# A change to a kernel

A Trainium2 kernel in Tile for eight cores. Each change is traced through the code before it is run; then its result is given, and at the end why.

## The inputs

From the reference program:

~~~python
D_MODEL = 1024
BATCH = 1
SEQ = 1024
DEPTH = 4
N_MIXERS = 3
BLOCK_Q = 128
EPS = 1e-6
GLA_HEADS = 4
GLA_KEY_DIM = D_MODEL // 2
GLA_VAL_DIM = D_MODEL
GLA_DK = GLA_KEY_DIM // GLA_HEADS
GLA_DV = GLA_VAL_DIM // GLA_HEADS
GLA_GATE_RANK = 16
GLA_GATE_NORMALIZER = 16.0
GLA_CHUNK = 64
GLA_IN = 2 * GLA_KEY_DIM + 2 * GLA_VAL_DIM + GLA_GATE_RANK
MLA_HEADS = 16
MLA_Q_RANK = 256
MLA_KV_RANK = 128
MLA_NOPE = 128
MLA_ROPE = 64
MLA_V = 128
MLA_WIDTH = MLA_HEADS * MLA_V
MLA_IN = MLA_Q_RANK + MLA_KV_RANK + MLA_ROPE + MLA_WIDTH
ROPE_THETA = 10000.0
SB_HEADS = 16
SB_HEAD_DIM = 64
SB_WIDTH = SB_HEADS * SB_HEAD_DIM
SB_IN = 4 * SB_WIDTH
N_GLA_LAYERS = (DEPTH + 2) // 3
N_MLA_LAYERS = (DEPTH + 1) // 3
N_SB_LAYERS = DEPTH // 3
kernel_name = "interleaved_gla_mla_stickbreaking_trunk"
_drawn_inputs = setup_float32
def setup_float32(seed: int = 0) -> dict:
    key = jax.random.key(0)
    ks = jax.random.split(key, 20)
    def w(k, shape, fan_in):
        return jax.random.normal(k, shape, jnp.float32) * (fan_in ** -0.5)
    def gain(k, shape):
        return 1.0 + 0.01 * jax.random.normal(k, shape, jnp.float32)
    nA, nB, nC = N_GLA_LAYERS, N_MLA_LAYERS, N_SB_LAYERS
    return {
        "x": jax.random.normal(ks[0], (BATCH, SEQ, D_MODEL), jnp.float32),
        "norm_g": gain(ks[1], (DEPTH, D_MODEL)),
        "final_g": gain(ks[2], (D_MODEL,)),
        "gla_w_in": w(ks[3], (nA, D_MODEL, GLA_IN), D_MODEL),
        "gla_w_gate2": w(ks[4], (nA, GLA_GATE_RANK, GLA_KEY_DIM), GLA_GATE_RANK),
        "gla_b_gate": 0.1 * jax.random.normal(ks[5], (nA, GLA_KEY_DIM), jnp.float32),
        "gla_norm_g": gain(ks[6], (nA, GLA_DV)),
        "gla_w_out": w(ks[7], (nA, GLA_VAL_DIM, D_MODEL), GLA_VAL_DIM),
        "mla_w_in": w(ks[8], (nB, D_MODEL, MLA_IN), D_MODEL),
        "mla_q_norm_g": gain(ks[9], (nB, MLA_Q_RANK)),
        "mla_kv_norm_g": gain(ks[10], (nB, MLA_KV_RANK)),
        "mla_w_uq": w(ks[11], (nB, MLA_Q_RANK, MLA_HEADS * (MLA_NOPE + MLA_ROPE)), MLA_Q_RANK),
        "mla_w_ukv": w(ks[12], (nB, MLA_KV_RANK, MLA_HEADS * (MLA_NOPE + MLA_V)), MLA_KV_RANK),
        "mla_w_out": w(ks[13], (nB, MLA_WIDTH, D_MODEL), MLA_WIDTH),
        "sb_w_in": w(ks[14], (nC, D_MODEL, SB_IN), D_MODEL),
        "sb_w_out": w(ks[15], (nC, SB_WIDTH, D_MODEL), SB_WIDTH),
    }
def setup_float32(seed=0):
    import zlib
    import numpy as np
    out = dict(_drawn_inputs(seed))
    spreads = {}
    factors = {'norm_g': 2.99,
     'final_g': 5.568,
     'gla_norm_g': 6.571,
     'mla_q_norm_g': 8.0,
     'mla_kv_norm_g': 8.0}
    for name, (base, spread) in spreads.items():
        noise = np.random.default_rng([zlib.crc32(name.encode()), seed]).standard_normal(out[name].shape)
        drawn = base * np.exp(spread * noise) if base else spread * noise
        out[name] = __import__('jax').numpy.asarray(drawn.astype(out[name].dtype))
    for name, factor in factors.items():
        out[name] = (out[name] * factor).astype(out[name].dtype)
    return out
def setup_inputs():
    return {k: jnp.asarray(v).astype(jnp.bfloat16) for k, v in setup_float32(0).items()}
~~~

## The kernel

This version passes the check below. Parts that the changes do not touch are left out, as marked.

~~~python
import contextlib
import numpy as np
import ml_dtypes
import concourse.bass as bass
from concourse import mybir
from concourse.libnrt import PhysicalAddress, get_dma_mask_from_physical
from concourse.replica_groups import logical_to_physical_core_id
DT = mybir.dt.bfloat16
H = mybir.dt.float16
F32 = mybir.dt.float32
AF = mybir.ActivationFunctionType
ALU = mybir.AluOpType
AX = mybir.AxisListType
G8 = [list(range(8))]
MESH = ("core_a", "core_b", "hbm")
EPS = 1e-6
# ... lines 17 to 52 left out
class K:
    pass
# ... lines 55 to 64 left out
def _build(tc, nc, ins, out, wp, ap, kp):
# ... lines 66 to 70 left out
    pid = nc.sync.partition_id()
    cur = K()
    @contextlib.contextmanager
    def banks(n1, n2, ns=0):
        with tc.psum_pool(name="ps", bufs=1, reuse_waits="tile") as pp:
            cur.pp, cur.n1, cur.n2, cur.ns = pp, n1, n2, ns
            yield
    def b1(shape, dt=F32):
        return cur.pp.tile(shape, dt, name="b1", tag="b1", bufs=cur.n1)
# ... lines 80 to 94 left out
    ident, _, m1, cm, mla_neg, sb_neg, ntri, nones, mend = (cst[:, 128 * i:128 * i + 128] for i in range(9))
    m2 = cst[:, 1152:1160]
    ident16, hident, xident, oident = (cst16[:, 128 * i:128 * i + 128] for i in range(4))
# ... lines 98 to 112 left out
    gB = [None] * 5
    def load_gain(i):
        src = ins["norm_g"][i:i + 1, :] if i < 4 else ins["final_g"][:].unsqueeze(0)
        t = wp.tile([128, 1024], DT, name="gain", tag="gain", bufs=2)
        (nc.sync.dma_start if i == 0 else wload)(out=t[:], in_=src.to_broadcast([128, 1024]))
        gB[i] = t
    def s2(i, shape, dt=DT):
        return kp.tile(shape, dt, name=f"s2_{i}", tag=f"s2_{i}", bufs=1)
    g0row = wp.tile([128, 1024], DT, name="gain", tag="gain", bufs=2)[0:1, :]
# ... lines 122 to 133 left out
        w.part = [None] * 4
# ... lines 135 to 144 left out
    def load_gla_out(w, j, tag_out):
        w.out = wp.tile([128, 8, 1024], DT, name="gla_out", tag=tag_out)
# ... lines 147 to 149 left out
    def load_mla():
        w = K()
        win = ins["mla_w_in"][0].rearrange("(k p) n -> p k n", p=128)
        w.lat = wp.tile([128, 8, 512], DT, name="mla_lat", tag="mla_lat")
        for k in range(0, 8, 2):
            wload(out=w.lat[:, k:k + 2, 0:448], in_=win[:, k:k + 2, 0:448])
        w.uq = wp.tile([128, 2, 384], DT, name="mla_uq")
        wload(out=w.uq[:], in_=ins["mla_w_uq"][0].rearrange("(k p) n -> p k n", p=128))
        w.ukv = wp.tile([128, 512], DT, name="mla_ukv")
# ... lines 159 to 161 left out
        w.tok = wp.tile([128, 128], H, name="tabtok")
        nc.sync.dma_start(out=w.tok[:], in_=d_tok[bass.ds(pid * 128, 128), :])
        w.tab = wp.tile([128, 2048], H, name="tabt")
        wload(out=w.tab[:], in_=d_tabt[:, :])
        w.g = []
        for i in range(2):
            t = wp.tile([128, 8, 1024], DT, name=f"mla_g{i}", tag=f"slotC{i}")
# ... lines 169 to 172 left out
            w.g.append(t)
        w.out = []
        wo = ins["mla_w_out"][0].rearrange("(k p) n -> p k n", p=128)
        for i in range(8):
            t = wp.tile([128, 2, 1024], DT, name=f"mla_out{i}", tag=f"slotD{i}")
            for k in range(2):
                wload(out=t[:, k], in_=wo[:, 2 * i + k])
            w.out.append(t)
        return w
    def mla_swaps(w):
        nc.gpsimd.tensor_copy(w.lat[:, :, 448:480], w.lat[:, :, 416:448])
        nc.gpsimd.tensor_copy(w.lat[:, :, 480:512], w.lat[:, :, 384:416])
        w.qr = wp.tile([128, 2, 128], DT, name="mla_qr")
        w.qs = wp.tile([128, 2, 128], DT, name="mla_qs")
        for h in range(2):
            o = 192 * h + 128
            nc.gpsimd.tensor_copy(w.qr[:, :, 64 * h:64 * h + 64], w.uq[:, :, o:o + 64])
            nc.gpsimd.tensor_copy(w.qs[:, :, 64 * h:64 * h + 32], w.uq[:, :, o + 32:o + 64])
            nc.gpsimd.tensor_copy(w.qs[:, :, 64 * h + 32:64 * h + 64], w.uq[:, :, o:o + 32])
    sbw = ins["sb_w_in"][0].rearrange("(k p) n -> p k n", p=128)
    def load_sb_qkv(w):
        def cols(dst, lo, n):
            st = 1024 // n
            for k in range(0, 8, st):
                wload(out=dst[:, k:k + st], in_=sbw[:, k:k + st, lo:lo + n])
        w.k = wp.tile([128, 8, 1024], DT, name="sb_k", tag="gla_w2")
        cols(w.k, 1024, 1024)
        w.q = wp.tile([128, 8, 1024], DT, name="sb_q", tag="gla_w3")
        cols(w.q, 0, 1024)
        w.v = []
        for i in range(2):
            w.v.append(wp.tile([128, 8, 512], DT, name=f"sb_v{i}", tag=f"gla_w{i}"))
            cols(w.v[i], 2048 + 512 * i, 512)
    def load_sb_g(w):
        w.g = wp.tile([128, 8, 1024], DT, name="sb_g", tag="slotC0")
        for k in range(8):
            wload(out=w.g[:, k], in_=sbw[:, k, 3072:4096])
    def load_sb_out(w):
        w.out = wp.tile([128, 8, 1024], DT, name="sb_out", tag="slotB")
# ... lines 212 to 214 left out
    wg0 = K()
    load_gla(0, wg0)
    load_gla_out(wg0, 0, "slotB")
    cfg.depth = 3
    load_gain(1)
    wm = load_mla()
    ws = K()
# ... lines 222 to 230 stand in the diff
    def warm(n):
        p = b1([128, 512])
# ... lines 233 to 244 stand in the diff
            if gain is None:
                gain = self.gb[:, sl]
            if add is not None:
                nc.vector.tensor_tensor(out=x[:, sl], in0=x[:, sl], in1=add, op=ALU.add)
# ... lines 249 to 281 stand in the diff
            m = min(4, n - c)
            pt = b1([128, m, 128], H)
            for i in range(m):
                nc.tensor.transpose(pt[:, i], src[:, 128 * (c + i):128 * (c + i) + 128], ident16)
            if c % 8 == 0:
# ... lines 287 to 355 stand in the diff
        cq = s2(0, [128, 4, 128], F32)
        em = s2(1, [128, 4, 128], F32)
        ep = s2(2, [128, 4, 128], F32)
        pkv = [b1([128, 2, 256]) for _ in range(2)]
        for h in range(4):
            nc.tensor.matmul(pkv[h // 2][:, h % 2], kdec[:, 128 * h:128 * h + 128], v[:, 256 * h:256 * h + 256],
# ... lines 362 to 370 stand in the diff
        pkT, pqT = b1([128, 4, 128]), b1([128, 4, 128])
        for i, p in ((1, pkT), (0, pqT)):
            for h in range(4):
                for k in range(8):
                    nc.tensor.matmul(p[:, h], w.part[i][:, k, 128 * h:128 * h + 128], hT[:, k],
                                     start=k == 0, stop=k == 7)
        kf = s2(16, [128, 4, 128], F32)
        nc.vector.tensor_tensor(out=kf[:], in0=pkT[:], in1=em[:], op=ALU.mult)
        khi = s2(0, [128, 2, 4, 128])
        klo = s2(17, [128, 2, 4, 128])
        nc.scalar.copy(khi[:, 0], kf[:])
        kx = s2(12, [128, 2, 4, 64], H)
# ... lines 383 to 389 stand in the diff
            for e in range(2):
                sl = slice(64 * e, 64 * e + 64)
                nc.vector.scalar_tensor_tensor(out=snd2[:, r, sl], in0=snd2[:, r - 1, sl],
                                               scalar=rcv[:, r - 1, 64:65], in1=rcvb[:, r - 1, sl],
                                               op0=ALU.mult, op1=ALU.add)
            if r == 4:
                nc.vector.scalar_tensor_tensor(out=qf[:], in0=pqT[:], scalar=128.0 ** -0.5, in1=ep[:],
                                               op0=ALU.mult, op1=ALU.mult)
# ... lines 398 to 406 stand in the diff
                                in0=qf[:].rearrange("p h (e t) -> p h e t", e=2),
# ... lines 408 to 431 stand in the diff
                sl = slice(64 * e, 64 * e + 64)
                trip = [(khi, khi), (klo, khi), (khi, klo)]
                for i, (ka, qa) in enumerate(trip):
                    nc.tensor.matmul(pat[sl, h, sl], ka[:, 0, h, sl], qa[:, 1, h, sl], start=i == 0, stop=i == 2)
        for h in range(4):
            nc.tensor.matmul(pat[0:64, h, 64:128], kx[:, 0, h], kx[:, 1, h], start=True, stop=True)
        nc.scalar.copy(at[0:64, :, 64:128], pat[0:64, :, 64:128])
        for e in range(2):
# ... lines 440 to 446 stand in the diff
            nc.tensor.matmul(p, at[:, h], v[:, 256 * h:256 * h + 256], start=True, stop=False)
            nc.tensor.matmul(p, qt[:, h], sin[:, 2 * h:2 * h + 2].rearrange("p a b -> p (a b)"),
                             start=False, stop=True)
        gssq = kp.tile([128, 4], F32, name="gssq", tag="gssq")
        junk = kp.tile([128, 256], DT, name="gjunk", tag="gjunk", bufs=1)
# ... lines 452 to 486 stand in the diff
            for k in range(8):
                nc.tensor.matmul(pg[:, i], wgt[:, k, 128 * (c + i):128 * (c + i) + 128], hT[:, k],
                                 start=k == 0, stop=k == 7)
        th = s2(11 + (c // 4) % 2, [128, 4, 128], H)
        nc.scalar.activation(th[:], pg[:], AF.Tanh, scale=0.5)
        def end():
# ... lines 493 to 506 stand in the diff
        ssq = kp.tile([128, 2], F32, name="lssq", tag="lssq")
        sgT = [s2(15 + i, [128, 8, 128], H) for i in range(2)]
        pga = b1([128, 4, 128])
        def gate_a(m):
            for k in range(8):
                nc.tensor.matmul(pga[:, m], w.g[0][:, k, 128 * m:128 * m + 128], hT[:, k], start=k == 0, stop=k == 7)
        def lat_T(a):
            pt = b2([128, 2, 128], H)
            for i in range(2):
                o = 256 * a + 128 * i
                nc.tensor.transpose(pt[:, i], lat[:, o:o + 128], ident16)
            if a:
                nc.scalar.copy(lsnd[:, 2:4], pt[:])
            else:
# ... lines 521 to 534 stand in the diff
        lat_T(1)
        gate_a(1)
# ... lines 537 to 548 stand in the diff
        g_end = gate_T(hT, w.g[0], 4, sgT[0][:, 4:8])
        lt = latT[:].rearrange("p k r t -> p k (r t)")
        qn = [s2(h, [128, 1024], H) for h in range(2)]
        kn = [s2(2 + h, [128, 1024], H) for h in range(2)]
        qr = [s2(4, [128, 1024], H), s2(17, [128, 1024], H)]
# ... lines 554 to 557 left out
        def kproj(h):
# ... lines 559 to 562 left out
            nc.scalar.copy(kn[h][:], p[:])
        def vproj(c):
            p = b2([128, 4, 256])
            for i in range(4):
                nc.tensor.matmul(p[:, i].rearrange("p (h x) -> p h x", h=2),
                                 lt[:, 2, 512 * c + 128 * i:512 * c + 128 * i + 128], wv, start=True, stop=True)
            if c:
                nc.vector.tensor_copy(vv[c][:], p[:])
            else:
                nc.scalar.copy(vv[c][:], p[:])
        def qproj(h):
# ... lines 574 to 578 left out
            nc.scalar.mul(qn[h][:], p[:], 192.0 ** -0.5)
        def qrope(c):
# ... lines 581 to 583 left out
            for dst, wt, off in ((ta, w.qr, 0), (tb, w.qs, 1024)):
                p = b1([128, 512])
                for k in range(2):
                    nc.tensor.matmul(p[:], wt[:, k], lt[:, k, sl], start=k == 0, stop=k == 1)
                nc.vector.tensor_tensor(out=dst[:], in0=p[:], in1=w.tab[:, off + 512 * c:off + 512 * c + 512], op=ALU.mult)
            for h in range(2):
                hs = slice(64 * h, 64 * h + 64)
                nc.vector.tensor_tensor(out=qr[h][hs, sl], in0=ta[hs], in1=tb[hs], op=ALU.add)
        kproj(0)
        vproj(1)
        kproj(1)
        g_end()
        load_sb_g(ws)
        qrope(1)
        qproj(0)
        rec, osnds = [], []
        for h in range(2):
            osnds.append(s2(9 + 2 * h, [128, 8, 128], H))
            rec.append(s2(10 + 2 * h, [128, 8, 128], H))
        units = [(h, i) for h in range(2) for i in (7, 3, 6, 2, 5, 1, 4, 0)]
        NU = len(units)
        st = [K() for _ in units]
# ... lines 606 to 615 left out
        def rowmax(u):
            nk = 128 * (units[u][1] + 1)
            st[u].nb = kp.tile([128, 1], F32, name="nb", tag="nb", bufs=4)
            nc.vector.tensor_reduce(st[u].nb[:], st[u].ps[:, 0:nk], axis=AX.X, op=ALU.max, negate=True)
        def expu(u):
# ... lines 621 to 623 left out
            ls = st[u].ls = kp.tile([128, 1], F32, name="ls", tag="ls", bufs=4)
            nc.scalar.activation(st[u].pe[:, 0:nk], st[u].ps[:, 0:nk], AF.Exp, bias=st[u].nb[:], accum_out=ls[:])
        def diag(u):
            rc = kp.tile([128, 1], F32, name="rc", tag="rc", bufs=4)
            nc.vector.reciprocal(rc[:], st[u].ls[:])
            st[u].dg = kp.tile([128, 128], H, name="dg", tag="dg", bufs=4)
            nc.vector.tensor_scalar(st[u].dg[:], hident, rc[:], None, op0=ALU.mult)
        def ptrans(u):
            i = units[u][1]
            st[u].pt = []
            for c in range(0, i + 1, 4):
                m = min(4, i + 1 - c)
                p = b1([128, 4, 128])
                for jj in range(m):
                    nc.tensor.matmul(p[:, jj], st[u].pe[:, 128 * (c + jj):128 * (c + jj) + 128], st[u].dg[:],
                                     start=True, stop=True)
                st[u].pt.append((c, m, p))
            st[u].ptt = s2(7 + u % 2, [128, 8, 128], H)
            for c, m, p in st[u].pt:
                if c == 0:
                    nc.scalar.copy(st[u].ptt[:, c:c + m], p[:, 0:m])
                else:
                    nc.vector.tensor_copy(st[u].ptt[:, c:c + m], p[:, 0:m])
        def pv(u):
            h, i = units[u]
            pot = b1([128, 128])
# ... lines 650 to 652 left out
            if i >= 4:
                nc.scalar.copy(osnds[h][:, i], pot[:])
            else:
                nc.vector.tensor_copy(osnds[h][:, i], pot[:])
            if i == 0:
                with tc.collective(replica_groups=G8, shared_outs=[rec[h][:]], sems=1) as cc:
                    n = cc.remote_dma_broadcast_einops(rec[h][:], osnds[h][:], remote_sem=cc.sems[0],
                                                       rearrange="R p S t -> S p R t")
                    cc.wait_inc(cc.sems[0], n, acquire=[rec[h][:]])
        def gated(h):
            for i in range(2):
                nc.vector.tensor_tensor(out=rec[h][:, 4 * i:4 * i + 4], in0=rec[h][:, 4 * i:4 * i + 4],
                                        in1=sgT[i][:].rearrange("p (r h) t -> p r h t", h=2)[:, :, h], op=ALU.mult)
        def gate_1(m):
            pg = b1([128, 128])
            for k in range(8):
                nc.tensor.matmul(pg[:], w.g[1][:, k, 128 * m:128 * m + 128], hT[:, k], start=k == 0, stop=k == 7)
            th = kp.tile([128, 128], H, name="th1", tag="th1")
            def end():
                nc.scalar.activation(th[:], pg[:], AF.Tanh, scale=0.5)
                nc.vector.scalar_tensor_tensor(out=sgT[1][:, m], in0=th[:], scalar=1.0, in1=pg[:],
                                               op0=ALU.add, op1=ALU.mult)
# ... lines 675 to 678 left out
        vproj(0)
# ... lines 680 to 682 left out
        for u in range(NU + 2):
# ... lines 684 to 696 left out
            if 0 <= u - 2 < NU:
                pv(u - 2)
# ... lines 699 to 702 left out
                g_end()
        gated(0)
        return rec, gated
    def mla_out(w, rec, gated, gb):
        load_sb_out(ws)
# ... lines 708 to 735 stand in the diff
                nc.tensor.matmul(p[:], hT[:, k], w.v[c][:, k], start=k == 0, stop=k == 7)
            if ks[-1] == 7:
                nc.vector.tensor_copy(vsnd[:, 4 * c:4 * c + 4], p[:].rearrange("p (a b) -> p a b", a=4))
        pvg = b2([128, 2, 512])
        vproj(0, range(8), pvg[:, 0])
        kT, qT = rk[:].rearrange("p r t -> p (r t)"), rq[:].rearrange("p r t -> p (r t)")
        vv = rv
        sgT = s2(15, [128, 8, 128], H)
        sps = [[None] * 8 for _ in range(2)]
        acc = [[None] * 8 for _ in range(2)]
        for h in range(2):
            groups = [(0, 1), (2, 3, 4), (5, 6, 7)]
            for gi, g in enumerate(groups):
                n = sum(1024 - 128 * j for j in g)
                t = wp.tile([128, n], H, name=f"sp{h}{gi}", tag=f"slotD{4 + 2 * h + gi}") if gi < 2 else s2(h, [128, n], H)
# ... lines 751 to 754 left out
            for gi, g in enumerate([(0, 1), (2, 3, 4, 5, 6)]):
                n = sum(896 - 128 * j for j in g)
                t = wp.tile([128, n], H, name=f"acc{h}{gi}", tag=f"slotD{2 * h + gi}")
# ... lines 758 to 764 left out
        def scores(j, c, e, stop):
            pss = [b1([128, 512]) for _ in range(2)]
# ... lines 767 to 776 left out
        def gate_mm(m):
            if not pga:
                pga.append(b1([128, 512]))
            for k in range(8):
                nc.tensor.matmul(pga[0][:, 128 * m:128 * m + 128], w.g[:, k, 128 * m:128 * m + 128], hT[:, k],
                                 start=k == 0, stop=k == 7)
        fill = [lambda i=i: vproj(1, range(2 * i, 2 * i + 2), pvg[:, 1]) for i in range(4)]
        fill += [lambda m=m: gate_mm(m) for m in range(4)]
        for j in range(7, -1, -1):
            lo = 128 * j
            if j == 3:
                exchange(rv, vsnd)
                load_gla(1, wg1)
            for c, e in chunks(j):
                pss = scores(j, c, e, True)
                if fill:
                    fill.pop(0)()
                for h in range(2):
                    nc.scalar.activation(sps[h][j][:, c - lo:e - lo], pss[h][:, 0:e - c], AF.Softplus)
            if j < 7:
                for h in range(2):
                    nc.gpsimd.tensor_copy(acc[h][j][:, 0:128], sps[h][j + 1][:, 0:128])
                    if j < 6:
                        nc.vector.tensor_tensor(out=acc[h][j][:, 128:], in0=sps[h][j + 1][:, 128:],
                                                in1=acc[h][j + 1], op=ALU.add)
# ... lines 802 to 804 left out
        th = s2(12, [128, 4, 128], H)
# ... lines 806 to 820 left out
        def o_evac(c):
            nc.vector.tensor_scalar(osnd[:, 4 * c:4 * c + 4],
                                    pot[:, 512 * c:512 * c + 512].rearrange("p (a b) -> p a b", a=4),
                                    0.5, None, op0=ALU.mult)
        queue = [full_scores(*p) for p in pairs[:AHEAD]]
        for u, (j, c, e) in enumerate(pairs):
            pss = queue.pop(0)
# ... lines 828 to 830 left out
            if u == 0:
                nc.scalar.activation(th[:].rearrange("p a b -> p (a b)"), pga[0][:], AF.Tanh, scale=0.5)
                nc.vector.scalar_tensor_tensor(out=sgT[:, 0:4].rearrange("p a b -> p (a b)"),
                                               in0=th[:].rearrange("p a b -> p (a b)"), scalar=1.0, in1=pga[0][:],
                                               op0=ALU.add, op1=ALU.mult)
            if u + AHEAD < len(pairs):
                queue.append(full_scores(*pairs[u + AHEAD]))
# ... lines 838 to 844 left out
        with tc.collective(replica_groups=G8, shared_outs=[orcv[:]], sems=1) as cc:
            n = cc.remote_dma_broadcast_einops(orcv[:], osnd[:], remote_sem=cc.sems[0], rearrange="R p S t -> S p R t")
            cc.wait_inc(cc.sems[0], n, acquire=[orcv[:]])
        gate_T(hT, w.g, 4, sgT[:, 4:8])()
        warm(6)
# ... lines 850 to 870 stand in the diff
    with banks(8, 0):
        nm = mla_out(wm, rec, gated, gB[2])
    load_gain(4)
# ... lines 874 to 900 stand in the diff
~~~

## The check

Each version is built for the chip and then run in the instruction-level simulator with its race detector on. The run must end, and the outputs must be finite and agree with the reference within bounds. A version can fail by a data race, a semaphore race, a deadlock, NaN or inf, wrong values, a read of memory that it has not written, or a refusal by the build. The simulator fills memory that was never written with NaN and refuses most reads of bytes that still belong to an earlier tile. Tile gives a tile its slot at its first write; tiles of one tag take their slots in the order in which the code first writes them, while other ready work may be reordered; a deadlock over slots is found when the kernel is built. The race detector takes semaphore waits and drains, with what follows from them, as order. Queue order serves between TensorE's matmuls and transposes, except in the row-tile case below; on another engine it does not order a compute instruction's write after an earlier compute instruction's read, whatever the distance. It also counts as data races, when nothing orders them, two engines on one PSUM bank and 32-partition quadrant, reads included; two matmuls from different row tiles of one tiling mode into one bank and quadrant; and two Pool instructions in which different Q7 cores both read or both write the same 16 partitions, the cores being counted from each operand's start partition. A wait on an engine's compute instruction covers its earlier compute instructions. Most reads of SBUF or PSUM bytes last written under another tensor's name are refused, padding included.

## Change 1, to the kernel above

~~~diff
--- before.py
+++ after.py
@@ -222,9 +222,9 @@
     nhalf = ap.tile([128, 4], F32, name="nhalf")
     nc.vector.memset(nhalf[:], -0.5)
     SPL = [(0, 512), (512, 256), (768, 256)]
-    def rstd_of(ssq, n, width):
+    def rstd_of(ssq, n, width, eps=EPS):
         ms = kp.tile([128, n], F32, name="ms", tag="ms", bufs=4)
-        nc.vector.tensor_scalar(ms[:], ssq, 1.0 / width, EPS, op0=ALU.mult, op1=ALU.add)
+        nc.vector.tensor_scalar(ms[:], ssq, 1.0 / width, eps, op0=ALU.mult, op1=ALU.add)
         r = kp.tile([128, n], F32, name="rstd", tag="rstd", bufs=4)
         nc.gpsimd.tensor_tensor(out=r[:], in0=ms[:], in1=nhalf[:, 0:n], op=ALU.pow)
         return r
@@ -233,12 +233,14 @@
         for i in range(n):
             nc.tensor.matmul(p[:], ident16, cst16[:], start=i == 0, stop=i == n - 1)
     class Norm:
-        def __init__(self, gb):
+        def __init__(self, gb, slot=None):
             self.gb = gb
             self.ssq = kp.tile([128, 3], F32, name="ssq", tag="ssq")
             self.xg = kp.tile([128, 1024], H, name="xg", tag="xg", bufs=1)
             self.junk = kp.tile([128, 512], DT, name="junk", tag="junk", bufs=1)
             self.part = kp.tile([128, 1], F32, name="part", tag="part")
+            if slot is not None:
+                self.raw = s2(slot, [128, 8, 128], H)
         def piece(self, i, add, gain=None):
             o, n = SPL[i]
             sl = slice(o, o + n)
@@ -249,33 +251,50 @@
                 src = x[:, sl]
             else:
                 src = xb[:, sl]
-            nc.scalar.activation(self.junk[:, 0:n], src, AF.Square, accum_out=self.ssq[:, i:i + 1])
-            if i == 2:
-                nc.vector.scalar_tensor_tensor(out=self.part[:], in0=self.ssq[:, 0:1], scalar=1024.0 * EPS,
-                                               in1=self.ssq[:, 1:2], op0=ALU.add, op1=ALU.add)
+            nc.scalar.activation(self.junk[:, 0:n], src, AF.Square, scale=1.0 / 512, accum_out=self.ssq[:, i:i + 1])
             nc.vector.scalar_tensor_tensor(out=self.xg[:, sl], in0=src, scalar=0.0625, in1=gain,
                                            op0=ALU.mult, op1=ALU.mult)
+            if i == 2:
+                nc.vector.scalar_tensor_tensor(out=self.part[:], in0=self.ssq[:, 0:1], scalar=EPS / 256,
+                                               in1=self.ssq[:, 1:2], op0=ALU.add, op1=ALU.add)
+        def tr(self, i):
+            o, n = SPL[i]
+            c, m = o // 128, n // 128
+            pt = b1([128, m, 128], H)
+            for k in range(m):
+                nc.tensor.transpose(pt[:, k], self.xg[:, 128 * (c + k):128 * (c + k) + 128], ident16)
+            if i == 0:
+                nc.scalar.copy(self.raw[:, c:c + m], pt[:])
+            else:
+                nc.vector.tensor_copy(self.raw[:, c:c + m], pt[:])
+        def pieces(self, adds, gains=(None,) * 3):
+            self.piece(0, adds[0], gains[0])
+            self.piece(1, adds[1], gains[1])
+            if self.raw is not None:
+                self.tr(0)
+            self.piece(2, adds[2], gains[2])
+            if self.raw is not None:
+                self.tr(1)
+            self.rstd()
+        raw = None
         def rstd(self):
-            ms = kp.tile([128, 1], F32, name="ms", tag="ms", bufs=4)
-            nc.vector.tensor_tensor(out=ms[:], in0=self.ssq[:, 2:3], in1=self.part[:], op=ALU.add)
-            r = kp.tile([128, 1], F32, name="rstd", tag="rstd", bufs=4)
-            nc.gpsimd.tensor_tensor(out=r[:], in0=ms[:], in1=nhalf[:, 0:1], op=ALU.pow)
-            return r
-        def hT(self, n=6):
-            r = self.rstd()
-            warm(n)
-            dg = kp.tile([128, 128], H, name="ndg", tag="dg", bufs=4)
-            nc.vector.tensor_scalar(dg[:], xident, r[:], None, op0=ALU.mult)
+            self.ms = kp.tile([128, 1], F32, name="ms", tag="ms", bufs=4)
+            nc.vector.tensor_tensor(out=self.ms[:], in0=self.ssq[:, 2:3], in1=self.part[:], op=ALU.add)
+            self.r = kp.tile([128, 1], F32, name="nrstd", tag="nrstd")
+            nc.gpsimd.tensor_tensor(out=self.r[:], in0=self.ms[:], in1=nhalf[:, 0:1], op=ALU.pow)
+        def last(self):
+            self.tr(2)
+            self.dg = kp.tile([128, 128], H, name="ndg", tag="dg", bufs=4)
+            nc.vector.tensor_scalar(self.dg[:], ident16, self.r[:], None, op0=ALU.mult)
+        def rows(self):
+            p = b1([128, 128])
+            nc.tensor.matmul(p[:], ones[:], self.dg[:], start=True, stop=True)
+            rB = self.rB = ap.tile([128, 128], F32, name="rB", tag="rB")
+            nc.scalar.copy(rB[:], p[:])
             hT = kp.tile([128, 8, 128], H, name="hT", tag="hT")
-            for c in range(0, 8, 4):
-                pt = b1([128, 4, 128])
-                for i in range(4):
-                    nc.tensor.matmul(pt[:, i], self.xg[:, 128 * (c + i):128 * (c + i) + 128], dg[:],
-                                     start=True, stop=True)
-                if c == 0:
-                    nc.vector.tensor_copy(hT[:, c:c + 4], pt[:])
-                else:
-                    nc.scalar.copy(hT[:, c:c + 4], pt[:])
+            for c in (0, 4):
+                nc.gpsimd.tensor_tensor(out=hT[:, c:c + 4], in0=self.raw[:, c:c + 4],
+                                        in1=rB[:].unsqueeze(1).to_broadcast([128, 4, 128]), op=ALU.mult)
             return hT
     def transpose_to(dst, src, n):
         for c in range(0, n, 4):
@@ -287,69 +306,73 @@
                 nc.vector.tensor_copy(dst[:, c:c + m], pt[:])
             else:
                 nc.scalar.copy(dst[:, c:c + m], pt[:])
-    def out_proj(lhs, w, groups, gb):
+    def out_proj(lhs, w, groups, gb, slot):
         po = [b1([128, 512]) for _ in range(3)]
         last = groups[-1][-1]
         first = groups[0][0]
-        nm = Norm(gb)
+        nm = Norm(gb, slot)
         for ks in groups:
             for i, (o, n) in enumerate(SPL):
                 for k in ks:
                     nc.tensor.matmul(po[i][:, 0:n], lhs(k), w(k)[:, o:o + n], start=k == first, stop=k == last)
-        for i, (o, n) in enumerate(SPL):
-            nm.piece(i, po[i][:, 0:n])
+        nm.pieces([po[i][:, 0:n] for i, (o, n) in enumerate(SPL)])
         return nm
-    def gla(nm, w, gb, hook=None, nw=6):
+    def gla(nm, w, gb, early, slot, hook):
         alT = kp.tile([17, 128], H, name="alT", tag="alT", bufs=1)
         at = s2(14, [128, 4, 128], H)
         snd2 = s2(8, [128, 8, 128], H)
         nc.gpsimd.memset(alT[:], 1.0)
         nc.gpsimd.memset(at[64:128, :, 0:64], 0.0)
         nc.gpsimd.memset(snd2[:, 0], 0.0)
-        hT = nm.hT(nw)
+        rcv = s2(7, [128, 8, 65], F32)
+        sin = s2(9, [128, 8, 128], H)
+        coll = tc.collective(replica_groups=G8, shared_outs=[rcv[:], sin[:]], sems=2)
+        cc = coll.__enter__()
+        raw = nm.raw
+        pk = b1([128, 512])
+        def kmm(ks):
+            for k in ks:
+                nc.tensor.matmul(pk[:], raw[:, k], w.part[1][:, k], start=k == 0, stop=k == 7)
+        kmm(range(0, 6))
+        nm.last()
+        kmm(range(6, 8))
         pa = b1([16, 128])
         for k in range(8):
-            nc.tensor.matmul(pa[:], w.a[:, k], hT[:, k], start=k == 0, stop=k == 7)
-        nc.vector.tensor_copy(alT[0:16], pa[:])
-        pk = b1([128, 512])
-        for k in range(2):
-            nc.tensor.matmul(pk[:], hT[:, k], w.part[1][:, k], start=k == 0, stop=False)
+            nc.tensor.matmul(pa[:], w.a[:, k], raw[:, k], start=k == 0, stop=k == 7)
+        hT = nm.rows()
+        nc.vector.tensor_tensor(out=alT[0:16], in0=pa[:], in1=nm.rB[0:16], op=ALU.mult)
+        pv = [b1([128, 512]) for _ in range(2)]
+        v = s2(3, [128, 1024], H)
+        def vmm(c, ks):
+            for k in ks:
+                nc.tensor.matmul(pv[c][:], raw[:, k], w.part[2][:, k, 512 * c:512 * c + 512],
+                                 start=k == 0, stop=k == 7)
+            if ks[-1] == 7:
+                nc.scalar.activation(v[:, 512 * c:512 * c + 512], pv[c][:], AF.Copy, scale=nm.r[:])
+        vmm(0, range(0, 3))
         pz = b1([128, 512])
         nc.tensor.matmul(pz[:], alT[:], w.g2[:], start=True, stop=True)
         sp = s2(10, [128, 512], H)
         nc.scalar.activation(sp[:], pz[:], AF.Softplus, scale=-1.0)
-        for k in range(2, 8):
-            nc.tensor.matmul(pk[:], hT[:, k], w.part[1][:, k], start=False, stop=k == 7)
-        pv = [b1([128, 512]) for _ in range(2)]
-        v = s2(3, [128, 1024], H)
-        def vproj(c):
-            for k in range(8):
-                nc.tensor.matmul(pv[c][:], hT[:, k], w.part[2][:, k, 512 * c:512 * c + 512],
-                                 start=k == 0, stop=k == 7)
-            nc.scalar.copy(v[:, 512 * c:512 * c + 512], pv[c][:])
+        vmm(0, range(3, 7))
         pd = b1([128, 512])
-        for k in range(4):
-            nc.tensor.matmul(pv[0][:], hT[:, k], w.part[2][:, k, 0:512], start=k == 0, stop=False)
         nc.tensor.matmul(pd[:], mend, sp[:], start=True, stop=True)
         paux = b1([128, 4, 8])
         for h in range(4):
             nc.tensor.matmul(paux[:, h], sp[:, 128 * h:128 * h + 128], m2, start=True, stop=True)
-        for k in range(4, 8):
-            nc.tensor.matmul(pv[0][:], hT[:, k], w.part[2][:, k, 0:512], start=False, stop=k == 7)
         ed = s2(1, [128, 512], F32)
         nc.scalar.activation(ed[:], pd[:], AF.Exp)
         eaux = kp.tile([128, 4, 8], F32, name="eaux", tag="eaux", bufs=1)
         nc.scalar.activation(eaux[:], paux[:], AF.Exp)
         kdec = s2(11, [128, 512], H)
-        nc.vector.tensor_tensor(out=kdec[:], in0=pk[:], in1=ed[:], op=ALU.mult)
-        nc.scalar.copy(v[:, 0:512], pv[0][:])
+        nc.vector.scalar_tensor_tensor(out=kdec[:], in0=pk[:], scalar=nm.r[:], in1=ed[:], op0=ALU.mult, op1=ALU.mult)
+        vmm(0, range(7, 8))
         snd = s2(6, [128, 8, 65], F32)
-        rcv = s2(7, [128, 8, 65], F32)
         sndb, rcvb = snd.bitcast(H), rcv.bitcast(H)
         nc.vector.tensor_copy(
             snd[:, :, 64:65].rearrange("p (h e) o -> p h e o", e=2),
             eaux[:, :, 6:7].unsqueeze(2).to_broadcast([128, 4, 2, 1]))
-        vproj(1)
+        vmm(1, range(8))
         pc = b1([128, 4, 128])
         for h in range(4):
             nc.tensor.matmul(pc[:, h], sp[:, 128 * h:128 * h + 128], m1, start=True, stop=True)
@@ -362,9 +385,8 @@
                              start=True, stop=True)
         nc.vector.tensor_copy(sndb[:, 0:4, 0:128], pkv[0][:].rearrange("p h (e c) -> p (h e) c", e=2))
         nc.scalar.copy(sndb[:, 4:8, 0:128], pkv[1][:].rearrange("p h (e c) -> p (h e) c", e=2))
-        with tc.collective(replica_groups=G8, shared_outs=[rcv[:]], sems=1) as cc:
-            n = cc.remote_dma_broadcast_einops(rcv[:], snd[:], remote_sem=cc.sems[0], rearrange="R p S c -> S p R c")
-            cc.wait_inc(cc.sems[0], n, acquire=[rcv[:]])
+        n = cc.remote_dma_broadcast_einops(rcv[:], snd[:], remote_sem=cc.sems[0], rearrange="R p S c -> S p R c")
+        cc.wait_inc(cc.sems[0], n, acquire=[rcv[:]])
         nc.vector.tensor_scalar(cq[:], pc[:], 42.0, -42.0, op0=ALU.min, op1=ALU.max)
         nc.scalar.activation(em[:], cq[:], AF.Exp, scale=-1.0)
         nc.scalar.activation(ep[:], cq[:], AF.Exp)
@@ -383,7 +405,6 @@
         nc.gpsimd.tensor_tensor(out=kx[:, 0], in0=kf[:, :, 0:64],
                                 in1=eaux[:, :, 4:5].to_broadcast([128, 4, 64]), op=ALU.mult)
         nc.gpsimd.tensor_tensor(out=klo[:, 0], in0=kf[:], in1=khi[:, 0], op=ALU.subtract)
-        sin = s2(9, [128, 8, 128], H)
         qf = s2(1, [128, 4, 128], F32)
         nc.vector.tensor_copy(snd2[:, 1], rcvb[:, 0, 0:128])
         for r in range(2, 8):
@@ -398,9 +419,9 @@
                 nc.scalar.copy(khi[:, 1], qf[:])
                 nc.gpsimd.tensor_tensor(out=kx[:, 1], in0=qf[:, :, 64:128],
                                         in1=eaux[:, :, 5:6].to_broadcast([128, 4, 64]), op=ALU.mult)
-        with tc.collective(replica_groups=G8, shared_outs=[sin[:]], sems=1) as cc:
-            n = cc.remote_dma_broadcast_einops(sin[:], snd2[:], remote_sem=cc.sems[0], rearrange="R p S c -> S p R c")
-            cc.wait_inc(cc.sems[0], n, acquire=[sin[:]])
+        n = cc.remote_dma_broadcast_einops(sin[:], snd2[:], remote_sem=cc.sems[1], rearrange="R p S c -> S p R c")
+        cc.wait_inc(cc.sems[1], n, acquire=[sin[:]])
+        coll.__exit__(None, None, None)
         nc.vector.tensor_tensor(out=klo[:, 1], in0=qf[:], in1=khi[:, 1], op=ALU.subtract)
         qt = s2(15, [128, 4, 128], H)
         nc.gpsimd.tensor_tensor(out=qt[:].rearrange("p h (e t) -> p h e t", e=2),
@@ -408,24 +429,25 @@
                                 in1=eaux[:, :, 0:2].unsqueeze(3).to_broadcast([128, 4, 2, 64]), op=ALU.mult)
         sgT = s2(4, [128, 8, 128], H)
         pgs = {}
+        gates = []
         def gate(m0, n):
-            c = m0 // 4 * 4
-            if c not in pgs:
-                pgs[c] = b1([128, 4, 128])
             for m in range(m0, m0 + n):
+                c = m // 4 * 4
+                if c not in pgs:
+                    pgs[c] = b1([128, 4, 128])
                 for k in range(8):
                     nc.tensor.matmul(pgs[c][:, m - c], w.part[3][:, k, 128 * m:128 * m + 128], hT[:, k],
                                      start=k == 0, stop=k == 7)
-        def gate_act(c):
-            th = s2(5, [128, 4, 128], H) if c == 0 else s2(11, [128, 4, 128], H)
-            nc.scalar.activation(th[:], pgs[c][:], AF.Tanh, scale=0.5)
-            return th, pgs[c]
-        def gate_end(c, tp):
-            nc.vector.scalar_tensor_tensor(out=sgT[:, c:c + 4], in0=tp[0][:], scalar=1.0, in1=tp[1][:],
-                                           op0=ALU.add, op1=ALU.mult)
-        gate(0, 4)
-        g0 = gate_act(0)
-        gate(4, 2)
+                if m - c == 3:
+                    th = s2(5, [128, 4, 128], H) if c == 0 else s2(11, [128, 4, 128], H)
+                    nc.scalar.activation(th[:], pgs[c][:], AF.Tanh, scale=0.5)
+                    gates.append((c, th, pgs[c]))
+        def gate_ends():
+            while gates:
+                c, th, p = gates.pop(0)
+                nc.vector.scalar_tensor_tensor(out=sgT[:, c:c + 4], in0=th[:], scalar=1.0, in1=p[:],
+                                               op0=ALU.add, op1=ALU.mult)
+        gate(0, early)
         pat = b1([128, 4, 128])
         for h in range(4):
             for e in range(2):
@@ -440,7 +462,8 @@
             sl = slice(64 * e, 64 * e + 64)
             nc.vector.tensor_tensor(out=at[sl, :, sl], in0=pat[sl, :, sl],
                                     in1=cm[sl, sl].unsqueeze(1).to_broadcast([64, 4, 64]), op=ALU.mult)
-        gate(6, 2)
+        done = max(early + 1, 2)
+        gate(early, done - early)
         po = [b1([128, 2, 256]) for _ in range(2)]
         for h in range(4):
             p = po[h // 2][:, h % 2]
@@ -452,35 +475,38 @@
         og = s2(2, [128, 1024], H)
         ogT = kp.tile([128, 8, 128], H, name="ogT", tag="hT")
         rs = []
-        gate_end(0, g0)
-        g4 = gate_act(4)
         def og_of(b):
             nc.vector.scalar_tensor_tensor(out=og[:, 512 * b:512 * b + 512].rearrange("p (a c) -> p a c", a=2),
                                            in0=po[b][:], scalar=0.0625,
                                            in1=w.gn[:].unsqueeze(1).to_broadcast([128, 2, 256]),
                                            op0=ALU.mult, op1=ALU.mult)
-        for b in range(2):
+        def squares(b):
             for h in (2 * b, 2 * b + 1):
                 nc.scalar.activation(junk[:], po[b][:, h % 2], AF.Square, accum_out=gssq[:, h:h + 1])
+        dgs = []
+        def diags(b):
+            for h in (0, 1):
+                dg = kp.tile([128, 128], H, name="odg", tag="dg", bufs=4)
+                nc.vector.tensor_scalar(dg[:], oident, rs[b][:, h:h + 1], None, op0=ALU.mult)
+                dgs.append(dg)
+        squares(0)
         og_of(1)
         rs.append(rstd_of(gssq[:, 0:2], 2, 256.0))
+        squares(1)
         og_of(0)
         rs.append(rstd_of(gssq[:, 2:4], 2, 256.0))
-        gate_end(4, g4)
-        dgs = []
-        for h in range(4):
-            dg = kp.tile([128, 128], H, name="odg", tag="dg", bufs=4)
-            nc.vector.tensor_scalar(dg[:], oident, rs[h // 2][:, h % 2:h % 2 + 1], None, op0=ALU.mult)
-            dgs.append(dg)
-        if hook:
-            hook()
-        warm(4)
+        hook()
+        gate(done, 8 - done)
+        diags(0)
+        diags(1)
+        gate_ends()
+        warm(3)
         pts = [b1([128, 4, 128]) for _ in range(2)]
         for k in range(8):
             nc.tensor.matmul(pts[k // 4][:, k % 4], og[:, 128 * k:128 * k + 128], dgs[k // 2][:], start=True, stop=True)
         for b in range(2):
             nc.vector.tensor_tensor(out=ogT[:, 4 * b:4 * b + 4], in0=pts[b][:], in1=sgT[:, 4 * b:4 * b + 4], op=ALU.mult)
-        return out_proj(lambda k: ogT[:, k], lambda k: w.out[:, k], [list(range(8))], gb)
+        return out_proj(lambda k: ogT[:, k], lambda k: w.out[:, k], [list(range(8))], gb, slot)
     def gate_T(hT, wgt, c, dst):
         pg = b1([128, 4, 128])
         for i in range(4):
@@ -493,14 +519,24 @@
             nc.vector.scalar_tensor_tensor(out=dst, in0=th[:], scalar=1.0, in1=pg[:], op0=ALU.add, op1=ALU.mult)
         return end
     def mla(nm, w):
-        hT = nm.hT()
-        latT = wp.tile([128, 4, 8, 128], H, name="latT", tag="slotB")
+        latT = wp.tile([128, 4, 8, 128], H, name="latT", tag="gla_w1")
+        coll = tc.collective(replica_groups=G8, shared_outs=[latT[:]], sems=2)
+        cc = coll.__enter__()
+        load_sb_qkv(ws)
         lat = kp.tile([128, 512], H, name="lat", tag="s2_7", bufs=1)
         lsnd = kp.tile([128, 4, 128], H, name="lsnd", tag="s2_8", bufs=1)
         plA, plB = b1([128, 256]), b1([128, 256])
-        for p, o in ((plA, 256), (plB, 0)):
-            for k in range(8):
-                nc.tensor.matmul(p[:], hT[:, k], w.lat[:, k, o:o + 256], start=k == 0, stop=k == 7)
+        def lmm(p, o, ks):
+            for k in ks:
+                nc.tensor.matmul(p[:], nm.raw[:, k], w.lat[:, k, o:o + 256], start=k == 0, stop=k == 7)
+        lmm(plA, 256, range(0, 6))
+        lmm(plB, 0, range(0, 2))
+        nm.last()
+        lmm(plA, 256, range(6, 8))
+        lmm(plB, 0, range(2, 8))
+        epx = kp.tile([128, 1], F32, name="epx", tag="epx")
+        nc.vector.tensor_scalar(epx[:], nm.ms[:], EPS, None, op0=ALU.mult)
+        hT = nm.rows()
         junk = kp.tile([128, 256], DT, name="gjunk", tag="gjunk", bufs=1)
         t1 = kp.tile([128, 64], F32, name="t1", tag="t1", bufs=1)
         t2 = kp.tile([128, 64], F32, name="t2", tag="t2", bufs=1)
@@ -521,14 +557,15 @@
                 nc.vector.tensor_copy(lsnd[:, 0:2], pt[:])
         nc.scalar.activation(junk[:, 0:128], plA[:, 0:128], AF.Square, accum_out=ssq[:, 1:2])
         nc.scalar.activation(junk[:], plB[:], AF.Square, accum_out=ssq[:, 0:1])
-        rA = rstd_of(ssq[:, 1:2], 1, 128.0)
-        nc.vector.tensor_tensor(out=t1[:], in0=plA[:, 128:192], in1=w.tok[:, 0:64], op=ALU.mult)
-        nc.vector.tensor_tensor(out=t2[:], in0=plA[:, 192:256], in1=w.tok[:, 64:128], op=ALU.mult)
+        rA = rstd_of(ssq[:, 1:2], 1, 128.0, epx[:])
+        for t, o in ((t1, 0), (t2, 64)):
+            nc.vector.scalar_tensor_tensor(out=t[:], in0=plA[:, 128 + o:192 + o], scalar=nm.r[:], in1=w.tok[:, o:o + 64],
+                                           op0=ALU.mult, op1=ALU.mult)
         for i in range(2):
             nc.vector.tensor_tensor(out=lat[:, 384 + 64 * i:448 + 64 * i], in0=t1[:], in1=t2[:], op=ALU.add)
         nc.vector.scalar_tensor_tensor(out=lat[:, 256:384], in0=plA[:, 0:128], scalar=rA[:], in1=w.gkv[:],
                                        op0=ALU.mult, op1=ALU.mult)
-        rB = rstd_of(ssq[:, 0:1], 1, 256.0)
+        rB = rstd_of(ssq[:, 0:1], 1, 256.0, epx[:])
         nc.vector.scalar_tensor_tensor(out=lat[:, 0:256], in0=plB[:], scalar=rB[:], in1=w.gq[:],
                                        op0=ALU.mult, op1=ALU.mult)
         gate_a(0)
@@ -537,12 +574,12 @@
         gate_a(2)
         lat_T(0)
         gate_a(3)
-        with tc.collective(replica_groups=G8, shared_outs=[latT[:]], sems=2) as cc:
-            for i in (1, 0):
-                n = cc.remote_dma_broadcast_einops(latT[:, 2 * i:2 * i + 2], lsnd[:, 2 * i:2 * i + 2],
-                                                   remote_sem=cc.sems[i], repeat="R p k t -> S p k R t")
-            for i in (1, 0):
-                cc.wait_inc(cc.sems[i], n, acquire=[latT[:, 2 * i:2 * i + 2]])
+        for i in (1, 0):
+            n = cc.remote_dma_broadcast_einops(latT[:, 2 * i:2 * i + 2], lsnd[:, 2 * i:2 * i + 2],
+                                               remote_sem=cc.sems[i], repeat="R p k t -> S p k R t")
+        for i in (1, 0):
+            cc.wait_inc(cc.sems[i], n, acquire=[latT[:, 2 * i:2 * i + 2]])
+        coll.__exit__(None, None, None)
         th = s2(11, [128, 4, 128], H)
         nc.scalar.activation(th[:], pga[:], AF.Tanh, scale=0.5)
         nc.vector.scalar_tensor_tensor(out=sgT[0][:, 0:4], in0=th[:], scalar=1.0, in1=pga[:], op0=ALU.add, op1=ALU.mult)
@@ -708,28 +745,45 @@
         load_gla_out(wg1, 1, "slotC1")
         gated(1)
         ks = [2 * r + h for h in range(2) for r in range(8)]
-        return out_proj(lambda k: rec[k % 2][:, k // 2], lambda k: w.out[k // 2][:, k % 2], [ks[:8], ks[8:]], gb)
+        return out_proj(lambda k: rec[k % 2][:, k // 2], lambda k: w.out[k // 2][:, k % 2], [ks[:8], ks[8:]], gb, 9)
     def sbk(nm, w, gb):
-        hT = nm.hT()
         rk, rq, rv = s2(3, [128, 8, 128], H), s2(2, [128, 8, 128], H), s2(13, [128, 8, 128], H)
         def exchange(dst, src):
             with tc.collective(replica_groups=G8, shared_outs=[dst[:]], sems=1) as cc:
                 n = cc.remote_dma_broadcast_einops(dst[:], src[:], remote_sem=cc.sems[0], rearrange="R p S t -> S p R t")
                 cc.wait_inc(cc.sems[0], n, acquire=[dst[:]])
         preload(AF.Softplus)
-        for dst, wt, tag, scale in ((rk, w.k, 4, 1.0), (rq, w.q, 14, 0.125)):
-            snd = s2(tag, [128, 8, 128], H)
-            for c in (0, 4):
-                p = b1([128, 4, 128])
-                for i in range(4):
-                    for k in range(8):
-                        nc.tensor.matmul(p[:, i], wt[:, k, 128 * (c + i):128 * (c + i) + 128], hT[:, k],
-                                         start=k == 0, stop=k == 7)
-                if c == 0:
-                    nc.scalar.mul(snd[:, c:c + 4], p[:], scale)
-                else:
-                    nc.vector.tensor_scalar(snd[:, c:c + 4], p[:], scale, None, op0=ALU.mult)
-            exchange(dst, snd)
+        snd = s2(4, [128, 8, 128], H)
+        pks = [b1([128, 4, 128]) for _ in range(2)]
+        def kmm(i, ks):
+            for k in ks:
+                nc.tensor.matmul(pks[i // 4][:, i % 4], w.k[:, k, 128 * i:128 * i + 128], nm.raw[:, k],
+                                 start=k == 0, stop=k == 7)
+        kmm(0, range(0, 6))
+        nm.last()
+        kmm(0, range(6, 8))
+        for i in range(1, 5):
+            kmm(i, range(8))
+        hT = nm.rows()
+        for c in (0, 4):
+            nc.vector.tensor_tensor(out=snd[:, c:c + 4], in0=pks[c // 4][:],
+                                    in1=nm.rB[:].unsqueeze(1).to_broadcast([128, 4, 128]), op=ALU.mult)
+            if c == 0:
+                for i in range(5, 8):
+                    kmm(i, range(8))
+        exchange(rk, snd)
+        snd = s2(14, [128, 8, 128], H)
+        for c in (0, 4):
+            p = b1([128, 4, 128])
+            for i in range(4):
+                for k in range(8):
+                    nc.tensor.matmul(p[:, i], w.q[:, k, 128 * (c + i):128 * (c + i) + 128], hT[:, k],
+                                     start=k == 0, stop=k == 7)
+            if c == 0:
+                nc.scalar.mul(snd[:, c:c + 4], p[:], 0.125)
+            else:
+                nc.vector.tensor_scalar(snd[:, c:c + 4], p[:], 0.125, None, op0=ALU.mult)
+        exchange(rq, snd)
         vsnd = s2(16, [128, 8, 128], H)
         def vproj(c, ks, p):
             for k in ks:
@@ -850,21 +904,19 @@
         ogT = kp.tile([128, 8, 128], H, name="sogT", tag="hT")
         for c in (0, 4):
             nc.vector.tensor_tensor(out=ogT[:, c:c + 4], in0=orcv[:, c:c + 4], in1=sgT[:, c:c + 4], op=ALU.mult)
-        return out_proj(lambda k: ogT[:, k], lambda k: w.out[:, k], [list(range(8))], gb)
+        return out_proj(lambda k: ogT[:, k], lambda k: w.out[:, k], [list(range(8))], gb, 13)
     with banks(8, 0):
-        ones = ap.tile([1, 128], DT, name="ones")
+        ones = ap.tile([128, 128], H, name="ones")
         nc.vector.memset(ones[:], 1.0)
         gp = [b1([128, 512]) for _ in range(2)]
         for c in range(2):
-            nc.tensor.matmul(gp[c][:], ones[:], g0row[:, 512 * c:512 * c + 512], start=True, stop=True)
-        nm = Norm(None)
-        for i, (o, n) in enumerate(SPL):
-            nm.piece(i, None, gp[o // 512][:, o % 512:o % 512 + n])
+            nc.tensor.matmul(gp[c][:], ones[0:1], g0row[:, 512 * c:512 * c + 512], start=True, stop=True)
+        nm = Norm(None, 13)
+        nm.pieces([None] * 3, [gp[o // 512][:, o % 512:o % 512 + n] for o, n in SPL])
         nc.gpsimd.tensor_copy(x[:], xb[:])
         load_gain(2)
-        nm = gla(nm, wg0, gB[1], lambda: mla_swaps(wm), 7)
+        nm = gla(nm, wg0, gB[1], 0, 9, lambda: mla_swaps(wm))
     load_gain(3)
-    load_sb_qkv(ws)
     wg1 = K()
     with banks(3, 2, 1):
         rec, gated = mla(nm, wm)
@@ -874,27 +926,31 @@
     with banks(6, 1):
         nm = sbk(nm, ws, gB[3])
     preload(AF.Softplus)
-    with banks(8, 0):
-        nm = gla(nm, wg1, gB[4])
-    r = nm.rstd()
-    y = kp.tile([128, 1024], DT, name="y", tag="h", bufs=1)
-    nc.vector.tensor_scalar(y[:], nm.xg[:], r[:], 512.0, op0=ALU.mult, op1=ALU.mult)
     NP = 4
     w = 1024 // NP
-    ya = [wp.tile([128, 8, w], DT, name=f"ya{i}", tag=f"slotD{i}") for i in range(NP)]
-    with tc.collective(replica_groups=G8, shared_outs=[t[:] for t in ya], sems=NP) as cc:
-        for arm in tc.SwitchCoreId([mybir.EngineType.Pool], n=512):
-            rank = arm.logical % 8
-            chip = arm.logical - rank
-            phys = [logical_to_physical_core_id(chip + r, arm.node_id_4) for r in range(8)]
-            masks = [get_dma_mask_from_physical(p, phys[0]) for p in phys]
-            to = PhysicalAddress.from_phys(phys[0], node_id=arm.node_id_4)
+    ya = []
+    fin = K()
+    def open_final():
+        ya.extend(wp.tile([128, 8, w], DT, name=f"ya{i}", tag=f"slotD{i}") for i in range(NP))
+        fin.coll = tc.collective(replica_groups=G8, shared_outs=[t[:] for t in ya], sems=NP)
+        fin.cc = fin.coll.__enter__()
+    with banks(8, 0):
+        nm = gla(nm, wg1, gB[4], 4, None, open_final)
+    y = kp.tile([128, 1024], DT, name="y", tag="h", bufs=1)
+    nc.vector.tensor_scalar(y[:], nm.xg[:], nm.r[:], None, op0=ALU.mult)
+    for arm in tc.SwitchCoreId([mybir.EngineType.Pool], n=512):
+        rank = arm.logical % 8
+        chip = arm.logical - rank
+        phys = [logical_to_physical_core_id(chip + r, arm.node_id_4) for r in range(8)]
+        masks = [get_dma_mask_from_physical(p, phys[0]) for p in phys]
+        to = PhysicalAddress.from_phys(phys[0], node_id=arm.node_id_4)
+        for i in range(NP):
+            fin.cc.remote_dma(ya[i][:, rank], y[:, w * i:w * i + w], remote_sem=fin.cc.sems[i], pid=to.pnc,
+                              routing_id=to.rid, dma_engine_mask=masks[rank])
+        if rank == 0:
             for i in range(NP):
-                cc.remote_dma(ya[i][:, rank], y[:, w * i:w * i + w], remote_sem=cc.sems[i], pid=to.pnc,
-                              routing_id=to.rid, dma_engine_mask=masks[rank])
-            if rank == 0:
-                for i in range(NP):
-                    cc.wait_inc(cc.sems[i], sum(bin(m).count("1") for m in masks), acquire=[ya[i][:]])
+                fin.cc.wait_inc(fin.cc.sems[i], sum(bin(m).count("1") for m in masks), acquire=[ya[i][:]])
+    fin.coll.__exit__(None, None, None)
     with tc.If(pid == 0):
         for i in range(NP):
             nc.sync.dma_start(out=out[0].rearrange("(r p) c -> p r c", p=128)[:, :, w * i:w * i + w], in_=ya[i][:])
~~~

### Trace

1. Hunks in order.
- `rstd_of` gains `eps`, a float or an AP.
- `Norm`: `raw` in an s2 slot, Square scale 1/512, the methods `tr`, `pieces`, `rstd`, `last`, `rows`; new tags `nrstd`, `rB`.
- `out_proj` takes `slot`.
- `gla`: one collective with two sems opened at the top; projections read `raw`; the gate split is changed.
- `mla`: `latT` moves from slotB to gla_w1; collective opened first; `load_sb_qkv` inside it; `epx`.
- `mla_out` passes slot 9.
- `sbk`: k projection from `raw`; out slot 13.
- `ones` becomes [128,128] fp16; start norm in slot 13; final collective opened from the hook.

2. Does the new scale agree? Square of x/512 summed gives S/2^18, and S = 1024·mean, so ssq = mean/256. `part` adds EPS/256, and the power −0.5 gives r = 16/sqrt(mean+EPS). xg holds x·g/16, hence xg·r is the normalised row. `dg` now uses `ident16`, the matrix that the plain transposes use, so its diagonal is 1. The final `y` drops the 512 for the same reason: the old r was 1/(32·sqrt), and 16·32 = 512. The values agree.

3. `rows`: `matmul(p, ones, dg)` gives p[i,t] = sum over k of 1·dg[k,t] = r[t]. All 128 rows of `ones` are written by the memset before any call. hT = raw·rB with token t on the free axis is right. It runs on Pool, with all operands in SBUF. `ones[0:1]` is fp16 against bf16 g0row; the kernel already multiplies bf16 weights with fp16 hT, so two 2-byte types meet as before.

4. `raw` bytes: SPL = 512, 256, 256. tr(0) fills blocks 0-3, tr(1) c=4, m=2 fills 4-5, tr(2) fills 6-7. Does any reader reach block 6 early? gla does `kmm(range(0, 6))`, then `last`, then 6-7; mla does plA 0-5, plB 0-1, `last`, then the rest; sbk does `kmm(0, range(0, 6))`, `last`, 6-7, and whole sums after. No unwritten block is read. The class attribute `raw = None` covers the last Norm, whose slot is None: `tr` is skipped and only xg and r are read.

5. Accumulation. pk: start at k=0, stop at 7, the transposes in another bank. The Trainium skill's PSUM page says that a first_mm clears bits over the whole bank and quadrants, and that a 2-byte transpose does so too. Each `pt`, `pa`, `pz`, `pd`, `paux` is its own b1 bank, so an open pv[0] split 0-2, 3-6, 7 is not cleared. `ks[-1] == 7` is true only on the third call, so the copy out comes once. In sbk, kmm(0) ends before kmm(1) starts in the same bank; pks[0] is complete at i=3, and the vector read of it comes while i=5..7 write pks[1]. No bank is shared.

6. Scaling. pk rows are tokens, so `scalar=nm.r` is right for kdec; v likewise by activation scale. `pa` is [16,128] with tokens free, so rB[0:16] fits and row 16 of alT stays 1. In mla the raw latent is lat/r; its epsilon must be EPS/r² = EPS·ms, and `epx` is exactly ms·EPS. The rope parts take nm.r. In sbk, k is feature by token, so rB broadcast over four blocks fits; q uses hT. A [P,1] fp32 scalar is legal on the Vector engine, per the Trainium skill's VectorE page. Each instruction touched has at most one PSUM tensor input.

7. PSUM slots. mla has three b1 banks: plA, plB, then `pt` of tr(2), then `p` of rows, then pga. pt is freed by its copy; p by the ACT copy to rB, which needs only dg and so r. Neither needs plA released. pga follows p. lat_T uses b2. The cycle suspected does not exist. sbk has six: pks two, pt, p, then q's two; enough. In gla with eight, the end holds pgs[0], two po and pgs[4], which leaves four banks for warm and the two pts; `gate_ends` and `diags` come before warm and pts.

8. Gate loops. First gla, early=0: `gate(0,0)` does nothing, done=2, gate(0,2), then gate(2,6): m=3 and m=7 append tanh. Second, early=4: gate(0,4), done=5, gate(4,1), gate(5,3). All eight m run once. th uses s2_5 and s2_11; kdec in 11 was last read by pkv long before.

9. s2 slots. First raw 13; mla's raw 9, written after sin (9) has been read by po. osnds[0] takes 9 after `rows` has read raw. mla_out's raw 9 is written by out_proj, after osnds[0] was sent. sbk's raw at 13 is written after rv has been read by the output. No reader of an older tile follows a newer writer in code order among printed lines.

10. Could gla_w1 deadlock? latT and sb_v1 share that tag. If sb_v1 were first written before latT, latT would wait for sbk, which needs latT. `coll.__enter__()` with `shared_outs=[latT[:]]` precedes `load_sb_qkv(ws)`. Opening must announce latT to peers, so its address must be held there; then latT waits only for wg0.part[1], last read by pkT, and sb_v1 waits for latT's last read in mla. Loads queued behind sb_v1 are sb_g and sb_out, which mla's attention does not read. No cycle on this reading; whether entry counts as the first write lies in the builder, not in printed lines.

11. Collectives: gla's opens with rcv (7) and sin (9), closes before the hook; mla's closes before the osnd broadcasts; the final one opens in the hook, after gla's exit. So none are nested. Each sem has one broadcast and one wait: sems[0] for rcv, sems[1] for sin. A sin write from a peer needs sin's slot owned here, which entry covers. ya takes slotD0-3, whose acc tiles ended in sbk.

12. Engine order: removed `with` blocks carry their waits over as `wait_inc` with the same acquire. Pool's hT and r and DVE's ms have recorded tile dependences. `dg` has four slots: ndg is read by rows before the four odg arrive. xg (one buffer) is read by tr(2) before the next Norm writes it.

13. Space: ones keeps 256 bytes per partition, rB adds 512 per buffer, epx and nrstd a padded line; raw reuses existing slots. Growth is small.

14. Every arithmetic and slot check closes. The riskiest new access is latT in gla_w1, and the early collective entry ahead of `load_sb_qkv(ws)` is what closes it; next is the early opening of the others. The forecast is a pass, with a slot deadlock as the remaining risk.

Verdict before the run: it passes the check (chance of passing: 77 in 100).

### Result

The version passed the check.

## Why change 1 passed

A near version deadlocked:

~~~text
concourse.bass_interp.DeadlockException: Deadlock detected!
Tile latT_723 (needed by I-724, InstRemoteDMABroadcastHostgenTriggerAnt from kernel.py::524) is waiting for a slot of tag 'gla_w1' of pool 'wts' (bufs=1); all of that tag's slots are held by sb_v1_715.
Tile sb_g_891 (needed by I-892, InstDMACopy from kernel.py::102) is waiting for a slot of tag 'slotC0' of pool 'wts' (bufs=1); all of that tag's slots are held by mla_g0_184.
If the tiles on a line above must be live at the same time, raise bufs= for their tag or give some of them another tag.
[cut]
~~~

From that version to this one:

~~~diff
--- before.py
+++ after.py
@@ -523,4 +523,5 @@
         coll = tc.collective(replica_groups=G8, shared_outs=[latT[:]], sems=2)
         cc = coll.__enter__()
+        load_sb_qkv(ws)
         lat = kp.tile([128, 512], H, name="lat", tag="s2_7", bufs=1)
         lsnd = kp.tile([128, 4, 128], H, name="lsnd", tag="s2_8", bufs=1)
@@ -917,5 +918,4 @@
         nm = gla(nm, wg0, gB[1], 0, 9, lambda: mla_swaps(wm))
     load_gain(3)
-    load_sb_qkv(ws)
     wg1 = K()
     with banks(3, 2, 1):
~~~

The easiest place to break was tag `gla_w1`, which the message shows with `bufs=1`. This change puts `latT`, moved from `slotB`, on that tag, which `sb_v1` from `load_sb_qkv` already used before the change. `sb_v1` is read only in `sbk`, which needs the result of `mla`, and `mla` needs `latT`. So `latT` must take the slot first. The deciding rule is the checker's: a tile takes its slot at its first write, and tiles of one tag are first written in code order.

`cc = coll.__enter__()` stands before `load_sb_qkv(ws)`, so `latT` comes first. `sb_v1` then waits only until the last reads of `lt` in `mla`.

In the near version `load_sb_qkv(ws)` ran before `mla(nm, wm)`. The message names the pair: `latT_723`, needed by I-724, waits for `gla_w1`, "held by sb_v1_715". Its frame `kernel.py::524` is the line `cc = coll.__enter__()`, so entry emits the instruction that claims the slot. The second line, `sb_g_891` waiting for `mla_g0_184` in `slotC0`, is likely a consequence: `mla`'s gate reads that tile. The build found this cycle, so no program reached a chip.

The trace in hindsight. The forecast was right. Step 10 decided it: it found the shared tag and the order of entry and load. It left open "whether entry counts as the first write"; the near message settles that, since I-724 comes from the entry line and needs `latT`. Step 10 also rested on an unprinted line: that `wg0.part[1]` is the earlier tile of `gla_w1` cannot be read, `load_gla` being left out. Its "Loads queued behind sb_v1 are sb_g and sb_out" is incomplete: `load_gla_out(wg1, 1, "slotC1")`, `load_gain(4)` and `load_gla(1, wg1)` follow as well, and `mla`'s attention reads none of them. The recounted numbers hold: 2^18, mean/256, 512, the gate splits and the b1 counts. The pass also settles the doubts over the early openings.

To carry over. When a collective's shared output moves to a single-buffer tag that a later weight load also uses, check that the collective's entry stands before that load, because the entry's instruction claims the slot.
